# A change to a kernel

A Trainium2 kernel in raw Bass. Each change is traced through the code before it is run; then its result is given, and at the end why.

## The inputs

From the reference program:

~~~python
D_MODEL = 1024
BATCH = 1
SEQ = 512
DEPTH = 1
PLE_DIM = 256
MLA_HEADS = 4
QK_NOPE_DIM = 128
QK_ROPE_DIM = 64
QK_HEAD_DIM = QK_NOPE_DIM + QK_ROPE_DIM
V_HEAD_DIM = 128
Q_LORA_RANK = 256
KV_LORA_RANK = 128
ROPE_THETA = 10000.0
MLA_WIDTH = MLA_HEADS * V_HEAD_DIM
Q_BLOCK = 128
MLSTM_HEADS = 4
MLSTM_HEAD_DIM = 128
MLSTM_WIDTH = MLSTM_HEADS * MLSTM_HEAD_DIM
CONV_WIDTH = 4
CHUNK = 64
D_MIX = MLA_WIDTH + MLSTM_WIDTH
IN_SIZES = (Q_LORA_RANK, KV_LORA_RANK, QK_ROPE_DIM, MLSTM_WIDTH, MLSTM_WIDTH, MLSTM_WIDTH, MLSTM_WIDTH, MLSTM_HEADS, MLSTM_HEADS)
D_IN = sum(IN_SIZES)
D_FF = ((8 * D_MODEL + 3 * 256 - 1) // (3 * 256)) * 256
EPS = 1e-6
DIFF_HEADS = 4
DIFF_HEAD_DIM = 64
DIFF_WIDTH = DIFF_HEADS * 2 * DIFF_HEAD_DIM
FOX_HEADS = 8
FOX_HEAD_DIM = 64
FOX_WIDTH = FOX_HEADS * FOX_HEAD_DIM
MIX_WIDTH = DIFF_WIDTH + FOX_WIDTH
IN_COLS = 3 * DIFF_WIDTH + 3 * FOX_WIDTH + FOX_HEADS
D_FF_2 = 4 * D_MODEL
N_BUCKETS = 32
MAX_DISTANCE = 128
NEG = -1e30
def setup_inputs(seed=0):
    out = dict(first_inputs(seed))
    for name, value in second_inputs(seed + 1).items():
        if name != "x":
            out[name + "_2"] = value
    return out
def setup_inputs(seed=0):
    import zlib
    import numpy as np
    out = dict(_drawn_inputs(seed))
    spreads = {}
    factors = {'q_norm': 4.841,
     'kv_norm': 2.756,
     'conv_b': 14.835,
     'gate_bias_i': 200.0,
     'b_f_2': 48.032,
     'lam_q1_2': 200.0,
     'lam_k1_2': 4.229,
     'lam_q2_2': 120.336,
     'lam_k2_2': 21.592,
     'subln_g_2': 2.743,
     'mlstm_norm': 5.226}
    for name, (base, spread) in spreads.items():
        noise = np.random.default_rng([zlib.crc32(name.encode()), seed]).standard_normal(out[name].shape)
        drawn = base * np.exp(spread * noise) if base else spread * noise
        out[name] = __import__('jax').numpy.asarray(drawn.astype(out[name].dtype))
    for name, factor in factors.items():
        out[name] = (out[name] * factor).astype(out[name].dtype)
    return out
~~~

## The kernel

This version passes the check below. Parts that the changes do not touch are left out, as marked.

~~~python
import math
from contextlib import ExitStack
import numpy as np
import concourse.bass as bass
from concourse import mybir
F32 = mybir.dt.float32
F32R = mybir.dt.float32r
I32 = mybir.dt.int32
ALU = mybir.AluOpType
ACT = mybir.ActivationFunctionType
AXIS_X = mybir.AxisListType.X
P = 128
S = 512
ST = S // P
# ... lines 15 to 17 left out
NEG = -1e30
Q_RANK, KV_RANK, ROPE, NOPE, MLA_V, MLA_H = 256, 128, 64, 128, 128, 4
ML_H, ML_D, ML_W, TAPS = 4, 128, 512, 4
# ... lines 21 to 27 left out
MLA_SCALE = float(np.float32((NOPE + ROPE) ** -0.5))
ML_SCALE = float(np.float32(ML_D ** -0.5))
GATE_F_ROW = 32
DF_H, DF_D, FX_H, FX_D = 4, 64, 8, 64
W2 = 512
FF2 = 4096
HALF2 = FF2 // P // 2
LAMBDA_INIT = 0.8 - 0.6 * math.exp(-0.3 * 0)
# ... lines 36 to 42 stand in the diff
SLAB = 8
PHASES = [("mv", 4), ("gates1", 1), ("mq", 4), ("mk", 4), ("mo0", 1), ("mo1", 1), ("mo2", 1), ("mo3", 1),
# ... lines 45 to 50 left out
GROUP = 4
# ... lines 52 to 55 left out
COLS, NCOLS = {}, 0
for _name, _n in [("attn_pre_norm", 8), ("attn_post_norm", 8), ("ffn_pre_norm", 8), ("ffn_post_norm", 8),
# ... lines 58 to 64 stand in the diff
         + [("attn_post", KD, KD), ("ffn_pre", KD, KD - 1), ("ffn_post", KD, KD), ("pre_2", KD, KD - 1)]
         + [("df", DF_H, 0)]
# ... lines 67 to 75 left out
SPLITS = ([f"mv{t}" for t in range(ST)] + [f"mq{h}" for h in range(4)] + [f"mk{h}" for h in range(4)] + ["r"]
# ... lines 77 to 81 left out
SPLIT_NO = {name: n for n, name in enumerate(SPLITS)}
# ... lines 83 to 102 left out
PROJECTED = ["dq0", "dk0", "dq1", "dk1", "dq2", "dk2", "dq3", "dk3", "fq0", "fk0", "fq1", "fk1", "fq2", "fk2", "fq3", "fk3"]
# ... lines 104 to 113 left out
LAG_HEAD = LAG_PV + ST
LAG_TAIL = {"ml": LAG_PV + 1, "mla": LAG_PV + 1, "df": LAG_PV + 1, "fx": LAG_PV + 1}
# ... lines 116 to 124 stand in the diff
SIN, COS = POS, TURNS
# ... lines 126 to 135 left out
def plan_psum(sem):
    uses, freed = {}, {}
    def use(key, bank, full, free, turns=1, step=0):
# ... lines 139 to 142 left out
    def split(name):
        return (sem.operand_lo, SPLIT_NO[name] + 1)
# ... lines 145 to 164 left out
        for step in range(HEADS[a] * ST + LAG_TAIL[a]):
# ... lines 166 to 217 left out
        use(("first", "glu", i), i, (sem.slab_used, SLAB0["glu"] + GROUP), glu_free(i))
# ... lines 219 to 249 left out
                use(("first", "up", i), (0, 1, 4, 5)[i], (sem.slab_used, SLAB0["up_0"] + GROUP), (sem.relu_done, i + 1))
# ... lines 251 to 259 left out
class Semaphores:
    def __init__(self, new):
# ... lines 262 to 295 left out
        self.operand_hi = new("operand_hi")
        self.operand_lo = new("operand_lo")
        self.out_gate = new("out_gate")
        self.gate_in = new("gate_in")
        self.score_ready = new("score_ready")
# ... lines 301 to 337 left out
        self.bias_row = new("bias_row")
        self.bias_stored = new("bias_stored")
# ... lines 340 to 355 left out
        self.out_summed = new("out_summed")
# ... lines 357 to 362 stand in the diff
        def sb(name, shape, dt):
            return ctx.enter_context(nc.sbuf_tensor(name, shape, dt))
        h_sb = sb("residual", [P, KD, S], F32)
        u_at = nc.sbuf_base
        u_hi, u_lo = sb("u_hi", [P, KD, S], F32R), sb("u_lo", [P, KD, S], F32R)
        arena_at = nc.sbuf_base
# ... lines 369 to 375 stand in the diff
        square = sb("square", [P, 3, P], F32)
        square_r = sb("square_r", [P, 3, P], F32R)
        cols = sb("cols", [P, NCOLS], F32)
        negmax = sb("negmax", [P, NEXP], F32)
        rowsum = sb("rowsum", [P, NEXP], F32)
# ... lines 381 to 391 stand in the diff
        def t(n):
            return tiles[:, n]
        def ar(n):
            return arena[:, n]
        def col(name, n=0):
            return cols[:, COLS[name] + n:COLS[name] + n + 1]
        sem = Semaphores(lambda name: ctx.enter_context(nc.semaphore(name)))
# ... lines 399 to 401 left out
        def full(eng, key, it=0, step=0):
            b, _, (filled, value) = uses[key]
            eng.wait_ge(filled, at(value, it, step))
            return bank[b]
# ... lines 406 to 412 stand in the diff
            start, n = PAIR_START[i // 2], i // 2 * 2 + 2
            if i == 0:
                return probsT[:, part, 0:P].rearrange("p (j q) -> p j q", q=P)
# ... lines 416 to 462 left out
        def _(pool):
            pool.dma_start(cols[:], cols_in).then_inc(sem.cols_loaded, 16)
            pool.dma_start(square[:], square_in).then_inc(sem.square_loaded, 16)
            pool.dma_start(onehot, onehot_in).then_inc(sem.onehot_loaded, 16)
            pool.dma_start(rel_bias, relb_in).then_inc(sem.onehot_loaded, 16)
            def sum_of_squares(name):
                for k in range(1, KD):
                    pool.wait_ge(sem.sq_done, SQ0[name] + k + 1)
                    if k > 1:
# ... lines 472 to 478 stand in the diff
            pool.dma_start(t(POS).bitcast(I32), pos_in.partition_broadcast(P)).then_inc(sem.pos_loaded, 16)
            sum_of_squares("ffn_pre")
            pool.wait_ge(sem.hidden_scaled, KF1)
            for k in range(2):
                pool.dma_start(t(TMP + k), pT_in[k * P:(k + 1) * P, :]).then_inc(sem.p_loaded, 16)
            pool.wait_ge(sem.ple_scaled, KD)
# ... lines 485 to 490 stand in the diff
                nc.gpsimd.tensor_tensor(h_sb[:, k], h_sb[:, k], t(k), ALU.add).then_inc(sem.pool_added, 1)
            pool.wait_ge(sem.bias_loaded, 16)
        @block.tensor
        def _(pe):
# ... lines 495 to 499 left out
            def three(o, ws, xs, first, last):
                pe.matmul(o, ws[0], xs[0], start=first, stop=False)
                pe.matmul(o, ws[0], xs[1], start=False, stop=False)
                return pe.matmul(o, ws[1], xs[0], start=False, stop=last)
# ... lines 504 to 511 left out
            def pair(hi, lo, rows=slice(0, P), cols_=slice(0, S)):
                return arena[rows, hi, cols_], arena[rows, lo, cols_]
# ... lines 514 to 592 left out
            def attention(a, score, values, tail, fill=projection):
                units = HEADS[a] * ST
                for step in range(units + LAG_TAIL[a]):
                    v = step - LAG_PV
                    if 0 <= v < units and v % 2:
# ... lines 598 to 602 left out
                        both, alone = bank[b][:, (i - 1) * P:(i + 1) * P], bank[b][:, i * P:(i + 1) * P]
# ... lines 604 to 625 left out
                    if 0 <= v < units:
# ... lines 627 to 629 left out
                        src = PROB + prob_slot(a, v)
# ... lines 631 to 659 left out
            pe.matmul(claim("bias")[0:DF_H, :], rel_bias, onehot, start=True, stop=True).then_inc(sem.bias_ready, 1)
            def ml_score(n, h, i):
# ... lines 662 to 665 left out
                if i == 0:
# ... lines 667 to 675 stand in the diff
                      True, True).then_inc(sem.score_ready, 1)
            attention("ml", ml_score, lambda h, j: pair(VH + j, VL + j, cols_=slice(h * P, (h + 1) * P)), True)
# ... lines 678 to 683 left out
            pe.wait_ge(sem.operand_lo, SPLIT_NO["cq1"] + 1)
# ... lines 685 to 688 left out
            pe.wait_ge(sem.operand_lo, SPLIT_NO["ckv"] + 1)
            for i in range(ST):
                x = [part[:, 2, i * P:(i + 1) * P] for part in (u_hi, u_lo)]
                three(claim(f"v{i}")[:, :], x, slab(0, slot, 4, S), True, True).then_inc(sem.values_ready, 1)
# ... lines 693 to 700 left out
            def mla_score(n, h, i):
                w = (i + 1) * P
# ... lines 703 to 712 stand in the diff
                pe.wait_ge(sem.mix_lo, heads)
# ... lines 714 to 763 left out
            pe.wait_ge(sem.operand_lo, SPLIT_NO["p1"] + 1)
# ... lines 765 to 778 left out
            def df_score(n, h, i):
                w = (i + 1) * P
                if n == 0:
# ... lines 782 to 797 stand in the diff
                for h in range(DF_H):
                    pe.wait_ge(sem.sq_done, SQ0["df"] + h + 1)
                    for i in range(ST):
                        last = pe.matmul(o[:, h * ST + i:h * ST + i + 1], t(SQ + h % 2)[:, i * P:(i + 1) * P], col("one"), start=True, stop=True)
                    last.then_inc(sem.stat_ready if h == DF_H - 1 else sem.df_stat, 1)
            def df_spreads():
                pe.wait_ge(sem.rstd_done, NORM_NO["df"] + 1)
                for h in range(DF_H):
# ... lines 806 to 809 left out
                    last.then_inc(sem.spread_ready if h == DF_H - 1 else sem.df_spread, 1)
# ... lines 811 to 821 left out
                    df_spreads()
# ... lines 823 to 838 stand in the diff
            for m in range(KD):
                slot, o = arrived("out2b", m // 2), claim(f"ob{m}")
                for k in range(KD // 2):
                    last = three(o[:, :], slab(0, slot, m % 2 * (KD // 2) + k), pair(MIX_HI + 4 + k, MIX_LO + 4 + k), k == 0, k == KD // 2 - 1)
# ... lines 843 to 888 left out
        def _(act):
            def slab_hi(s, it=0, step=0):
# ... lines 891 to 895 left out
                    act.wait_ge(sem.slab_used, at(s - 1, it, step))
# ... lines 897 to 902 stand in the diff
                nc.scalar.activation(roots[:, RSTD0[name]], o[:, 0:ST], ACT.Sqrt, scale=1.0 / width, bias=col(eps)).then_inc(sem.root_done, 1)
            def square_into(name, k, src):
                n = NORM_NO[name]
                if k == 0:
                    if n:
                        act.wait_ge(sem.stat_ready, n)
                    dst = t(SSUM)
                else:
                    if k > 2:
                        act.wait_ge(sem.ssum_done, ADD0[name] + k - 2)
                    dst = t(SQ + k % 2)
                nc.scalar.activation(dst, src, ACT.Square).then_inc(sem.sq_done, 1)
            def pre_hi(r, ready, s, norm=None, gain=None, also=None):
                for k in range(KD):
# ... lines 917 to 919 left out
                    nc.scalar.activation(u_hi[:, k], h_sb[:, k], ACT.Copy, scale=col(gain, k) if gain else 1.0).then_inc(sem.u_hi, 1)
# ... lines 921 to 926 left out
            def rows_of_factors(name):
                nc.scalar.activation(t(RSTD), full(act, ("spread", name))[:, :], ACT.Copy).then_inc(sem.rstd_copied, 1)
# ... lines 929 to 982 left out
            nc.scalar.activation(e_row, e_row, ACT.Exp, scale=-1.0).then_inc(sem.act_step, 1)
            act.wait_ge(sem.act_step, 1)
            nc.scalar.activation(l_row, e_row, ACT.Ln, bias=cols[0:ML_H, COLS["one"]:COLS["one"] + 1]).then_inc(sem.gate_log, 1)
# ... lines 986 to 992 left out
            for n in range(8):
                name, h = ("mq", "mk")[n // 4], n % 4
                slab_hi(SLAB0["mq"] + n + 1)
                if n >= 2:
                    act.wait_ge(sem.operand_lo, SPLIT_NO["mq0"] + n - 1)
                act.wait_ge(sem.conv_in, n + 1)
                nc.scalar.activation(conv_tile(n), conv_input(n), ACT.Identity, scale=col("conv_w", (TAPS - 1) * 8 + n),
                                     bias=col("conv_b", n)).then_inc(sem.conv_start, 1)
                if n:
                    convolved(n - 1)
# ... lines 1003 to 1009 stand in the diff
            nc.scalar.activation(exp_m[:, :], o[:, half:2 * half], ACT.Exp, scale=-1.0).then_inc(sem.gate_cols_done, 1)
            act.wait_ge(sem.gate_cols_done, 1)
            nc.scalar.activation(bias_rows, full(act, "bias")[0:DF_H, :], ACT.Copy).then_inc(sem.bias_row, 1)
            def ml_filled(key):
                if key[:2] == "cq":
                    n = int(key[2])
                    act.wait_ge(sem.rank_copied, n + 1)
                    if n == 0:
                        act.wait_ge(sem.angle_reduced, 1)
                        nc.scalar.activation(t(SIN), t(POS), ACT.Sin, scale=col("sign"))
                        act.wait_ge(sem.angle_abs, 1)
                        nc.scalar.activation(t(COS), t(TURNS), ACT.Sin, scale=-1.0, bias=col("half_pi")).then_inc(sem.rope_tables, 1)
# ... lines 1022 to 1028 stand in the diff
            def ml_exp(n, h, i, j):
                w = (i + 1) * P
# ... lines 1031 to 1033 left out
                nc.scalar.activation(tiles[:, PROB + exp_slot("ml", n, 0), 0:w], o[:, 0:w], ACT.Exp,
                                     bias=neg_m[:, i * ML_H + h:i * ML_H + h + 1]).then_inc(sem.exp_done, 1)
            def normed_head(a, mix, ctx_first):
                def run(step):
# ... lines 1038 to 1044 left out
                    if h is not None:
                        act.wait_ge(sem.head_normed, (0 if a == "ml" else ML_H) + h + 1)
                        nc.scalar.activation(ar(MIX_HI + mix + h), t(TMP + 1), ACT.Copy).then_inc(sem.mix_hi, 1)
                return run
            def ml_ctx(h):
                o = full(act, ("ctx", "ml", h))
# ... lines 1051 to 1056 stand in the diff
            act.wait_ge(sem.head_normed, ML_H - 1)
            act.wait_ge(sem.rank_copied, 3)
            nc.scalar.activation(t(RANK_SQ[2]), t(PROB + 2), ACT.Square).then_inc(sem.sq_done, 1)
# ... lines 1060 to 1066 left out
            for n in range(2):
                operand_hi(f"kpe{n}", arena[n * ROPE:(n + 1) * ROPE, A_KPE_H], tiles[0:ROPE, TMP])
            root("ml3", P)
# ... lines 1070 to 1076 stand in the diff
            def mla_filled(key):
                operand_hi(key, ar(QH + int(key[2])), full(act, key)[:, :], MLA_SCALE)
# ... lines 1079 to 1081 left out
            def plain_head(a, rows):
                def run(step):
                    if a == "mla" and step == 2:
                        act.wait_ge(sem.head_normed, ML_H)
                        nc.scalar.activation(ar(MIX_HI + 4 + ML_H - 1), t(TMP + 1), ACT.Copy).then_inc(sem.mix_hi, 1)
                    h = at_head(a, step, LAG_HEAD)
                    if h is not None:
                        r, tile = rows(h)
                        nc.scalar.activation(arena[r, MIX_HI + tile], full(act, ("ctx", a, h))[r, :], ACT.Copy).then_inc(sem.mix_hi, 1)
                return run
            attention("mla", softmax_exp("mla"), plain_head("mla", lambda h: (slice(0, P), h)), mla_filled)
            def copy_and_square(name, norm, slabs, it):
                for i in range(2):
# ... lines 1095 to 1101 left out
                    nc.scalar.activation(tiles[:, m], o[:, :], ACT.Copy).then_inc(sem.out_copied, 1)
# ... lines 1103 to 1137 left out
            def keep_projection(k):
                for n in range(k + 1 if k else 0, min(k + 2, KD)):
                    act.wait_ge(sem.y_scaled, KD + n + 1)
                    nc.scalar.activation(t(n), full(act, f"proj{n}")[:, :], ACT.Copy).then_inc(sem.proj_done, 1)
            pre_hi(2, lambda k: act.wait_ge(sem.h_done, KD + k + 1), SLAB0["ple"], also=keep_projection)
            def ple(m):
# ... lines 1144 to 1148 left out
                nc.scalar.activation(t(TMP + m % 2), o[:, :], ACT.Sigmoid).then_inc(sem.ple_sigmoid, 1)
# ... lines 1150 to 1157 left out
            slab_hi(SLAB0["dq0"])
# ... lines 1159 to 1168 stand in the diff
            slab_hi(SLAB0["dq1"])
            act.wait_ge(sem.bias_loaded, 16)
            for b in range(DF_H):
                operand_hi(f"bias{b}", bias_tile(0, b), tiles[:, MO + b, 0:BIAS_W])
# ... lines 1173 to 1180 left out
            nc.scalar.activation(e_row, e_row, ACT.Exp, scale=-1.0).then_inc(sem.act_step, 1)
            act.wait_ge(sem.act_step, 2)
            nc.scalar.activation(l_row, e_row, ACT.Ln, bias=cols[0:FX_H, COLS["one"]:COLS["one"] + 1]).then_inc(sem.forget_log, 1)
# ... lines 1184 to 1190 left out
            o = full(act, ("stat", "df"))
# ... lines 1192 to 1198 stand in the diff
                nc.scalar.activation(ar(MIX_HI + h), t(TMP + h % 2), ACT.Copy).then_inc(sem.mix_hi, 1)
            slab_hi(SLAB0["fv"] + 3)
            tokens_hi("fv", VH, "pre_2")
            def fx_filled(key):
# ... lines 1203 to 1206 left out
                nc.scalar.activation(part[:, m], full(act, key)[:, :], ACT.Copy).then_inc(sem.part_kept, 1)
# ... lines 1208 to 1220 left out
            for half in range(2):
                first = KF1 + half * HALF2
# ... lines 1223 to 1256 left out
        def _(dve):
            steps = [0]
            def link(ins):
                steps[0] += 1
                ins.then_inc(sem.dve_step, 1)
# ... lines 1262 to 1266 left out
            def low(dst, src, hi, scale=1.0):
                if isinstance(scale, float) and scale == 1.0:
                    return tt(dst, src, hi.bitcast(F32), ALU.subtract)
                return stt(dst, src, scale, hi.bitcast(F32), ALU.mult, ALU.subtract)
            def slab_lo(s, it=0, step=0):
# ... lines 1272 to 1275 left out
                low(w_lo[:, s % 2], raw[:, s % 2], w_hi[:, s % 2]).then_inc(sem.slab_lo, 1)
# ... lines 1277 to 1282 stand in the diff
                for i in range(ST):
                    split_bank(f"{name}{i}", hi + i, lo + i, rstds[:, RSTD0[norm], i:i + 1] if norm else 1.0)
            def add_square(name, k, it=0, step=0, before=0):
# ... lines 1286 to 1288 left out
                tt(t(SSUM), t(SSUM), t(SQ + k % 2), ALU.add).then_inc(sem.ssum_done, 1)
            def clear_sum(name):
                dve.wait_ge(sem.stat_ready, NORM_NO[name])
                nc.vector.memset(t(SSUM), 0.0).then_inc(sem.ssum_done, 1)
# ... lines 1293 to 1303 left out
            def pre_lo(k, r, s, norm=None, gain=None):
                dve.wait_ge(sem.u_hi, KD * r + k + 1)
                if gain:
                    low(u_lo[:, k], h_sb[:, k], u_hi[:, k], col(gain, k)).then_inc(sem.u_lo, 1)
# ... lines 1308 to 1394 left out
            nc.vector.memset(root_table[:, :], 0.0).then_inc(sem.table_zero, 1)
            dve.wait_ge(sem.cols_loaded, 16)
# ... lines 1397 to 1405 stand in the diff
                pre_lo(k, 0, SLAB0["mv"], "attn_pre", "attn_pre_norm")
            dve.wait_ge(sem.square_loaded, 16)
            nc.vector.tensor_copy(square_r[:, :, :], square[:, :, :]).then_inc(sem.square_cast, 1)
            set_selectors()
# ... lines 1410 to 1414 left out
            rows = slice(0, ML_H)
            f_rows = slice(GATE_F_ROW, GATE_F_ROW + ML_H)
            r, a, l, f = (tiles[rows, PROB + n] for n in range(4))
            m, bm, zero = tiles[rows, TMP], tiles[rows, TMP + 1], tiles[rows, SQ]
# ... lines 1419 to 1423 left out
            nc.vector.tensor_scalar(f, f, cols[rows, c + 1:c + 2], None, ALU.add).then_inc(sem.gate_rows, 1)
            nc.vector.tensor_scalar(r, r, cols[rows, c:c + 1], None, ALU.add).then_inc(sem.gate_rows, 1)
# ... lines 1426 to 1434 left out
            for n in range(8):
# ... lines 1436 to 1443 left out
                for d in range(1, TAPS):
                    ins = stt(acc[:, d:S], o[:, 0:S - d], col("conv_w", (TAPS - 1 - d) * 8 + n), acc[:, d:S], ALU.mult, ALU.add)
                    if d < TAPS - 1:
                        link(ins)
                ins.then_inc(sem.conv_done, 1)
# ... lines 1449 to 1451 left out
            def rank(key):
                n = ("cq0", "cq1", "ckv").index(key)
                tt(t(PROB + n), full(dve, key)[:, :], t(RSTD), ALU.mult).then_inc(sem.rank_copied, 1)
            def ml_taken(key):
                if key[0] == "c":
                    dve.wait_ge(sem.pT_ready, UNIT0["ml"] + ML_H * ST - (key == "cq0"))
                    rank(key)
                elif key[0] == "m":
                    h = int(key[2])
                    z = full(dve, key)
                    dve.wait_ge(sem.operand_lo, SPLIT_NO["mk3"] + 1)
                    tt(t(MO + h), z[:, :], t(RSTD), ALU.mult).then_inc(sem.gate_in, 1)
            dve.wait_ge(sem.gate_log, 1)
            link(stt(f, f, 0.0, l, ALU.min, ALU.subtract))
            link(nc.vector.tensor_tensor_scan(a, zero, f, 0.0, ALU.add, ALU.add))
            tt(r, r, a, ALU.subtract).then_inc(sem.r_done, 1)
# ... lines 1468 to 1474 stand in the diff
            dve.wait_ge(sem.gate_cols_done, 1)
# ... lines 1476 to 1495 left out
            def mix_low(a, h, r, tile, src):
                dve.wait_ge(sem.mix_hi, HEAD0[a] + h + 1)
                low(arena[r, MIX_LO + tile], src, arena[r, MIX_HI + tile]).then_inc(sem.mix_lo, 1)
            def ml_normed(h):
                factor = rstd(f"ml{h}")
# ... lines 1501 to 1507 stand in the diff
                h = at_head("ml", step, LAG_HEAD + 2)
# ... lines 1509 to 1520 left out
                link(nc.vector.tensor_scalar(ang, turns_, col("inv_freq"), None, ALU.mult))
# ... lines 1522 to 1538 left out
            for n in range(2):
                stt(t(PROB + n), t(PROB + n), col("q_norm", n), factor[:, :], ALU.mult, ALU.mult).then_inc(sem.rank_scaled, 1)
            factor = rstd("ckv")
            stt(t(PROB + 2), t(PROB + 2), col("kv_norm"), factor[:, :], ALU.mult, ALU.mult).then_inc(sem.rank_scaled, 1)
# ... lines 1543 to 1545 left out
            dve.wait_ge(sem.mix_lo, ML_H - 1)
# ... lines 1547 to 1549 left out
            tt(tiles[low_rows, TMP + 1], o[high_rows, :], tiles[high_rows, SIN], ALU.mult).then_inc(sem.rope_read, 1)
            dve.wait_ge(sem.rope_read, 1)
            link(tt(tiles[low_rows, TMP], tiles[low_rows, TMP], tiles[low_rows, TMP + 1], ALU.add))
            tt(tiles[low_rows, TMP], tiles[low_rows, TMP], tiles[low_rows, RSTD], ALU.mult).then_inc(sem.rope_added, 1)
# ... lines 1554 to 1556 left out
            for n in range(2):
                o, swapped = full(dve, f"qpe{2 * n}"), full(dve, f"qpe{2 * n + 1}")
                dve.wait_ge(sem.operand_lo, SPLIT_NO["qpe0" if n else "kpe1"] + 1)
                link(tt(t(TMP), o[:, :], t(COS), ALU.mult))
# ... lines 1561 to 1567 stand in the diff
                split_bank(f"kn{h}", A_KH + h, A_KL + h)
            def mla_split(key):
                split_bank(key, QH + int(key[2]), QL + int(key[2]), MLA_SCALE)
# ... lines 1571 to 1654 left out
            def projected(key):
                n = PROJECTED.index(key)
                o = full(dve, key)
                if n:
# ... lines 1659 to 1668 stand in the diff
            projected("dk0")
# ... lines 1670 to 1686 left out
            rows = slice(0, FX_H)
            raw_f = tiles[rows, TMP + 1]
            def df_taken(key):
# ... lines 1690 to 1692 left out
                tt(raw_f, full(dve, key)[rows, :], tiles[rows, RSTD], ALU.mult).then_inc(sem.forget_in, 1)
            def df_split(key):
                if key != "gates2":
# ... lines 1696 to 1707 stand in the diff
            dve.wait_ge(sem.forget_log, 1)
            link(stt(a, f, 0.0, l, ALU.min, ALU.subtract))
# ... lines 1710 to 1716 stand in the diff
                stt(t(TMP + h % 2), kept[:, h], sub_gain[:, 0:1], factor[:, :], ALU.mult, ALU.mult).then_inc(sem.head_normed, 1)
# ... lines 1718 to 1734 left out
            for m in range(KD):
# ... lines 1736 to 1740 left out
                tt(t(m), o[:, :], part[:, m], ALU.add).then_inc(sem.out_summed, 1)
# ... lines 1742 to 1748 left out
            for half in range(2):
                first = KF1 + half * HALF2
# ... lines 1751 to 1807 left out
def pack(i):
# ... lines 1809 to 1813 left out
    swap = np.r_[ROPE // 2:ROPE, 0:ROPE // 2]
# ... lines 1815 to 1848 left out
    for half in range(2):
        first = half * FF2 // 2
        if half == 0:
            slabs += by_group(i["w_up_2"])
            first = GROUP * P
# ... lines 1854 to 1860 left out
def columns(i):
# ... lines 1862 to 1875 left out
    c[:, COLS["eps_down"]] = EPS * DOWN * DOWN
    c[:, COLS["one"]] = 1.0
    n = np.arange(P) % (ROPE // 2)
# ... lines 1879 to 1884 stand in the diff
    d = np.maximum(dist, 1).astype(np.float32)
    large = exact + (np.log(d / np.float32(exact)) / np.float32(math.log(MAX_DISTANCE / exact)) * np.float32(BUCKETS - exact))
    return np.where(dist < exact, dist, np.minimum(large.astype(np.int32), BUCKETS - 1))
def kernel(**inputs):
# ... lines 1889 to 1893 left out
        i[name.removesuffix("_2") + "_2" if name.endswith("_2") else name] = a[0] if name not in ("rel_bias_2",) else a
# ... lines 1895 to 1900 stand in the diff
    square[:, 2] = square[::-1, 0]
# ... lines 1902 to 1911 left out
~~~

## The check

Each version is built for the chip and then run in the instruction-level simulator with its race detector on. The run must end, and the outputs must be finite and agree with the reference within bounds. A version can fail by a data race, a semaphore race, a deadlock, NaN or inf, wrong values, a read of memory that it has not written, or a refusal by the build. The simulator fills memory that was never written with NaN and refuses most reads of bytes that still belong to an earlier tile.

## Change 1, to the kernel above

~~~diff
--- before.py
+++ after.py
@@ -36,7 +36,7 @@
 DF_SCALE = DF_D ** -0.5
 FX_SCALE = FX_D ** -0.5
 BUCKETS, MAX_DISTANCE = 32, 128
-BIAS_W = 3 * P
+BIAS_W = 2 * P
 DOWN = 2.0 ** -32
 CLAMP = 2.0 ** 58
 OVERFLOWS = 2.0 ** 28.5
@@ -58,7 +58,7 @@
                   ("ln_attn_pre_2", 8), ("ln_attn_post_2", 8), ("ln_mlp_pre_2", 8), ("ln_mlp_post_2", 8),
                   ("q_norm", 2), ("kv_norm", 1), ("mlstm_norm", 4), ("subln", 1), ("conv_w", 32), ("conv_b", 8),
                   ("gate_bias", 2), ("b_f_2", 1), ("lam", 4), ("eps", 1), ("eps_down", 1), ("one", 1),
-                  ("inv_freq", 1), ("sign", 1), ("half_pi", 1)]:
+                  ("inv_freq", 1), ("sign", 1), ("half_pi", 1), ("zero", 1), ("pick", 8), ("pick_ml", 4)]:
     COLS[_name] = NCOLS
     NCOLS += _n
 NORMS = ([("attn_pre", KD, KD - 1)] + [(f"ml{h}", 1, 0) for h in range(ML_H - 1)] + [("cq", 2, 0), ("ckv", 1, 0), ("ml3", 1, 0)]
@@ -116,9 +116,25 @@
 DF_SPREAD_BANKS = (0, 1, 2, 7)
 PAIR_START, PAIR_COLS = (0, 3 * P), 11 * P
 MIX_HI, MIX_LO, SET = 0, 8, 16
-QH, QL, KH, KL, VH, VL, ROWS_HI, ROWS_LO, SEL, BIAS = (SET + n for n in (0, 4, 8, 12, 16, 20, 24, 25, 26, 24))
-A_QPE_H, A_QPE_L, A_KH, A_KL, A_KPE_H, A_KPE_L, A_VH, A_VL = (SET + n for n in (8, 10, 12, 16, 20, 21, 22, 26))
+QH, QL, KH, KL, VH, VL, ROWS, SEL, BIAS = (SET + n for n in (0, 4, 8, 12, 16, 20, 24, 26, 12))
+A_QPE, A_KH, A_KL, A_KPE_H, A_KPE_L, A_VH, A_VL = (SET + n for n in (8, 12, 16, 20, 21, 22, 26))
 ARENA = SET + 30
+HALF = P // 2
+def df_tiles(h):
+    first = SET + 6 * (h % 2)
+    return {"q": (first, first + 1), "k": (first + 2, first + 3), "low": (first + 4, first + 5)}
+FX_TILES = [{"q": (40, 41), "one": (42, 43), "k": (44, 45), "low": (12, 13)},
+            {"q": (16, 17), "one": (18, 19), "k": (20, 21), "low": (14, 15)},
+            {"q": (22, 23), "one": (24, 25), "k": (26, 27), "low": (28, 29)},
+            {"q": (40, 41), "one": (42, 43), "k": (44, 45), "low": (30, 31)}]
+def head_rows(j):
+    return slice(j * HALF, (j + 1) * HALF)
+def operand_tiles(key):
+    h = int(key[2])
+    return (df_tiles(h) if key[0] == "d" else FX_TILES[h])[key[1]]
+def low_tiles(key):
+    h = int(key[2])
+    return (df_tiles(h) if key[0] == "d" else FX_TILES[h])["low"]
 PROB, MO, TMP, SSUM, SQ, RSTD, NTILES = 0, 4, 8, 10, 11, 13, 14
 RANK_SQ = (PROB + 3, SQ + 1, MO + 2)
 POS, TURNS = MO, MO + 1
@@ -357,6 +373,11 @@
         self.df_spread = new("df_spread")
         self.df_stat = new("df_stat")
         self.sel_set = new("sel_set")
+        self.bias_near = new("bias_near")
+        self.key_twice = new("key_twice")
+        self.fox_query = new("fox_query")
+        self.fox_key = new("fox_key")
+        self.fox_rows = new("fox_rows")
 def build(nc, xT, pT_in, pos_in, cols_in, square_in, onehot_in, relb_in, stream, out):
     scratch = nc.dram_tensor("bias_rows", [DF_H, S], F32, kind="Internal").ap()
     with ExitStack() as ctx:
@@ -369,7 +390,9 @@
         arena = sb("arena", [P, ARENA, S], F32R)
         part = nc.alloc_sbuf_tensor_at("part", [P, KD, S], F32, offset=u_at + -u_at % 32)
         kept = nc.alloc_sbuf_tensor_at("kept", [P, DF_H, S], F32, offset=arena_at + -arena_at % 32 + (MIX_HI + 4) * S * 4)
+        tiles_at = nc.sbuf_base
         tiles = sb("tiles", [P, NTILES, S], F32)
+        forget_rows = nc.alloc_sbuf_tensor_at("forget_rows", [P, S], F32R, offset=tiles_at + -tiles_at % 32 + SSUM * S * 4)
         probsT = sb("probsT", [P, 2, PAIR_COLS], F32R)
         raw = sb("raw_slab", [P, 2, SLAB * P], F32)
         w_hi, w_lo = sb("w_hi", [P, 2, SLAB * P], F32R), sb("w_lo", [P, 2, SLAB * P], F32R)
@@ -381,11 +404,10 @@
         rowinv = negmax
         rstds = sb("rstds", [P, len(NORMS) + DF_H - 1, ST], F32)
         roots = rstds
-        neg_m, exp_m = sb("neg_m", [P, ML_H * ST], F32), sb("exp_m", [P, ML_H * ST], F32)
-        lam_prod, lam_exp, lam = sb("lam_prod", [P, 2], F32), sb("lam_exp", [P, 2], F32), sb("lam", [P, 1], F32)
-        root_table = sb("root_table", [P, 1], F32)
-        sub_gain = sb("sub_gain", [P, 1], F32)
-        lam_inv = sb("lam_inv", [P, 1], F32)
+        small = sb("small", [P, 2 * ML_H * ST + 8], F32)
+        neg_m, exp_m = small[:, 0:ML_H * ST], small[:, ML_H * ST:2 * ML_H * ST]
+        lam_prod, lam_exp, lam, root_table, sub_gain, lam_inv = (
+            small[:, 2 * ML_H * ST + c:2 * ML_H * ST + c + n] for c, n in ((0, 2), (2, 2), (4, 1), (5, 1), (6, 1), (7, 1)))
         bank = [ctx.enter_context(nc.psum_tensor(f"bank{n}", [P, S], F32)) for n in range(8)]
         ident = square[:, 0]
         ident_r, mask_r, flip_r = (square_r[:, n] for n in range(3))
@@ -406,7 +428,7 @@
         onehot, rel_bias = tiles[64:64 + BUCKETS, PROB], tiles[64:64 + BUCKETS, PROB + 1, 0:DF_H]
         bias_rows = tiles[0:DF_H, SSUM]
         def bias_tile(part, h):
-            flat = arena[:, BIAS:BIAS + 6].rearrange("p t n -> p (t n)")
+            flat = arena[:, BIAS:BIAS + 4].rearrange("p t n -> p (t n)")
             at_ = (part * DF_H + h) * BIAS_W
             return flat[:, at_:at_ + BIAS_W]
         def transposed(part, i):
@@ -472,7 +494,7 @@
                         pool.wait_ge(sem.ssum_done, ADD0[name] + k - 1)
                     nc.gpsimd.tensor_tensor(t(SSUM), t(SSUM), t(SQ + k % 2), ALU.add).then_inc(sem.ssum_done, 1)
             sum_of_squares("attn_pre")
-            pool.wait_ge(sem.bias_row, 1)
+            pool.wait_ge(sem.bias_near, 1)
             pool.dma_start(scratch, bias_rows).then_inc(sem.bias_stored, 16)
             pool.wait_ge(sem.bias_stored, 16)
             pool.wait_ge(sem.head_normed, 1)
@@ -485,6 +507,35 @@
             skewed = bass.AP(tensor=scratch.tensor, offset=scratch.offset, ap=[[1, P], [S, DF_H], [1, BIAS_W]])
             pool.dma_start(tiles[:, MO:MO + DF_H, 0:BIAS_W], skewed).then_inc(sem.bias_loaded, 16)
             sum_of_squares("pre_2")
+            def copy(dst, src):
+                return nc.gpsimd.tensor_copy(dst, src)
+            for h in range(DF_H):
+                pool.wait_ge(sem.operand_lo, SPLIT_NO[f"dk{h}"] + 1)
+                for j in range(2):
+                    own, other = head_rows(j), head_rows(1 - j)
+                    for tile in (df_tiles(h)["k"][j], df_tiles(h)["low"][j]):
+                        last = copy(arena[other, tile], arena[own, tile])
+                last.then_inc(sem.key_twice, 1)
+            def fox_operands(p):
+                pool.wait_ge(sem.operand_hi, SPLIT_NO[f"fq{p}"] + 1)
+                for j in range(2):
+                    own, other = head_rows(j), head_rows(1 - j)
+                    copy(arena[own, FX_TILES[p]["one"][j]], arena[own, FX_TILES[p]["q"][j]])
+                    last = copy(arena[other, FX_TILES[p]["one"][j]], col("pick", 2 * p + j)[other].to_broadcast([HALF, S]))
+                last.then_inc(sem.fox_query, 1)
+                pool.wait_ge(sem.operand_hi, SPLIT_NO[f"fk{p}"] + 1)
+                for j in range(2):
+                    own, other = head_rows(j), head_rows(1 - j)
+                    last = copy(arena[other, FX_TILES[p]["k"][j]], arena[own, FX_TILES[p]["k"][j]])
+                last.then_inc(sem.fox_key, 1)
+            fox_operands(0)
+            fox_operands(1)
+            pool.wait_ge(sem.operand_lo, SPLIT_NO["ncum"] + 1)
+            for h in range(FX_H):
+                other = head_rows(1 - h % 2)
+                copy(arena[other, FX_TILES[h // 2]["low"][h % 2]], forget_rows[other, :]).then_inc(sem.fox_rows, 1)
+            fox_operands(2)
+            fox_operands(3)
             sum_of_squares("mlp_pre_2")
             for k in range(0, KD, 2):
                 pool.wait_ge(sem.y_scaled, 3 * KD + k + 1)
@@ -667,9 +718,7 @@
                     pe.wait_ge(sem.operand_lo, SPLIT_NO["r"] + 1)
                 if n == 0:
                     pe.wait_ge(sem.sel_set, 1)
-                sel = arena[0:ML_H, SEL + h // 4, (h % 4) * P:(h % 4 + 1) * P]
-                pe.matmul(o[:, 0:w], sel, arena[0:ML_H, ROWS_HI, 0:w], start=True, stop=False)
-                pe.matmul(o[:, 0:w], sel, arena[0:ML_H, ROWS_LO, 0:w], start=False, stop=False)
+                pe.matmul(o[:, 0:w], arena[:, SEL, h * P:(h + 1) * P], arena[:, ROWS, 0:w], start=True, stop=False)
                 pe.matmul(o[:, i * P:w], ident_r, mask_r, start=False, stop=True).then_inc(sem.score_ready, 1)
                 o = claim(("score", "ml", n, 1))
                 three(o[:, 0:w], pair(QH + h, QL + h, cols_=slice(i * P, w)), pair(KH + h, KL + h, cols_=slice(0, w)),
@@ -703,10 +752,9 @@
                 o = claim(("score", "mla", n, 0))
                 if i == 0:
                     pe.wait_ge(sem.operand_lo, SPLIT_NO[f"qn{h}"] + 1)
-                rows = slice((h % 2) * ROPE, (h % 2 + 1) * ROPE)
                 three(o[:, 0:w], pair(QH + h, QL + h, cols_=slice(i * P, w)), pair(A_KH + h, A_KL + h, cols_=slice(0, w)), True, False)
-                three(o[:, 0:w], pair(A_QPE_H + h // 2, A_QPE_L + h // 2, rows, slice(i * P, w)),
-                      pair(A_KPE_H, A_KPE_L, rows, slice(0, w)), False, False)
+                for keys in (A_KPE_H, A_KPE_L):
+                    pe.matmul(o[:, 0:w], arena[:, A_QPE + h, i * P:w], arena[:, keys, 0:w], start=False, stop=False)
                 pe.matmul(o[:, i * P:w], ident_r, mask_r, start=False, stop=True).then_inc(sem.score_ready, 1)
             attention("mla", mla_score, lambda h, j: pair(A_VH + j, A_VL + j, cols_=slice(h * P, (h + 1) * P)), False, mla_fill)
             def output_projection(name, norm, heads):
@@ -782,16 +830,16 @@
                     pe.wait_ge(sem.operand_lo, SPLIT_NO["bias3"] + 1)
                 if i == 0:
                     pe.wait_ge(sem.operand_lo, SPLIT_NO[f"dk{h}"] + 1)
+                    pe.wait_ge(sem.key_twice, h + 1)
                 near = min(w, BIAS_W)
                 for j in range(2):
-                    rows = slice(j * DF_D, (j + 1) * DF_D)
                     o = claim(("score", "df", n, j))
-                    three(o[:, 0:w], pair(QH + h, QL + h, rows, slice(i * P, w)), pair(KH + h, KL + h, rows, slice(0, w)), True, False)
-                    for part in range(2):
-                        pe.matmul(o[:, w - near:w], flip_r, bias_tile(part, h)[:, BIAS_W - near:BIAS_W], start=False, stop=False)
-                        for far in range(0, w - near, P):
-                            pe.matmul(o[:, far:far + P], flip_r, bias_tile(part, h)[:, 0:P], start=False, stop=False)
-                    pe.matmul(o[:, i * P:w], ident_r, mask_r, start=False, stop=True).then_inc(sem.score_ready, 1)
+                    queries = arena[:, df_tiles(h)["q"][j], i * P:w]
+                    pe.matmul(o[:, 0:w], queries, arena[:, df_tiles(h)["k"][j], 0:w], start=True, stop=False)
+                    pe.matmul(o[:, 0:w], queries, arena[:, df_tiles(h)["low"][j], 0:w], start=False, stop=False)
+                    pe.matmul(o[:, w - near:w], flip_r, bias_tile(0, h)[:, BIAS_W - near:BIAS_W], start=False, stop=False)
+                    pe.matmul(o[:, w - near:w], flip_r, bias_tile(1, h)[:, BIAS_W - near:BIAS_W], start=False,
+                              stop=True).then_inc(sem.score_ready, 1)
             attention("df", df_score, lambda h, j: pair(VH + j, VL + j, cols_=slice(h * P, (h + 1) * P)), False)
             def df_stats():
                 o = claim(("stat", "df"))
@@ -823,16 +871,14 @@
             def fx_score(n, h, i):
                 w = (i + 1) * P
                 o = claim(("score", "fx", n, 0))
-                if n == 0:
-                    pe.wait_ge(sem.operand_lo, SPLIT_NO["ncum"] + 1)
+                p, j = h // 2, h % 2
                 if i == 0:
-                    pe.wait_ge(sem.operand_lo, SPLIT_NO[f"fk{h // 2}"] + 1)
-                rows = slice((h % 2) * FX_D, (h % 2 + 1) * FX_D)
-                three(o[:, 0:w], pair(QH + h // 2, QL + h // 2, rows, slice(i * P, w)),
-                      pair(KH + h // 2, KL + h // 2, rows, slice(0, w)), True, False)
-                sel = arena[0:FX_H, SEL + h // 4, (h % 4) * P:(h % 4 + 1) * P]
-                pe.matmul(o[:, 0:w], sel, arena[0:FX_H, ROWS_HI, 0:w], start=False, stop=False)
-                pe.matmul(o[:, 0:w], sel, arena[0:FX_H, ROWS_LO, 0:w], start=False, stop=False)
+                    pe.wait_ge(sem.operand_lo, SPLIT_NO[f"fk{p}"] + 1)
+                    pe.wait_ge(sem.fox_key, p + 1)
+                    pe.wait_ge(sem.fox_rows, h + 1)
+                for queries, keys in (("q", "k"), ("one", "low")):
+                    pe.matmul(o[:, 0:w], arena[:, FX_TILES[p][queries][j], i * P:w], arena[:, FX_TILES[p][keys][j], 0:w],
+                              start=queries == "q", stop=False)
                 pe.matmul(o[:, i * P:w], ident_r, mask_r, start=False, stop=True).then_inc(sem.score_ready, 1)
             attention("fx", fx_score, lambda h, j: pair(VH + j, VL + j, cols_=slice(h // 2 * P, (h // 2 + 1) * P)), False, fx_fill)
             pe.wait_ge(sem.mix_lo, 20)
@@ -897,6 +943,11 @@
                 nc.scalar.activation(w_hi[:, s % 2], raw[:, s % 2], ACT.Copy).then_inc(sem.slab_hi, 1)
             def operand_hi(name, dst, src, scale=1.0):
                 nc.scalar.activation(dst, src, ACT.Copy, scale=scale).then_inc(sem.operand_hi, 1)
+            def stacked_hi(name, pair_, src, scale=1.0):
+                for j in range(2):
+                    own = head_rows(j)
+                    ins = nc.scalar.activation(arena[own, pair_[j]], src[own, :], ACT.Copy, scale=scale)
+                ins.then_inc(sem.operand_hi, 1)
             def root(name, width, eps="eps"):
                 n = NORM_NO[name]
                 o = full(act, ("stat", name))
@@ -1003,7 +1054,7 @@
             convolved(7)
             slab_hi(SLAB0["mo1"])
             act.wait_ge(sem.r_done, 1)
-            operand_hi("r", arena[0:ML_H, ROWS_HI], tiles[0:ML_H, PROB])
+            operand_hi("r", arena[0:ML_H, ROWS], tiles[0:ML_H, PROB])
             o = full(act, "gate_cols")
             half = ML_H * ST
             nc.scalar.activation(neg_m[:, :], o[:, 0:half], ACT.Copy, scale=-1.0)
@@ -1022,7 +1073,6 @@
                         act.wait_ge(sem.pT_ready, UNIT0["ml"] + ML_H * ST)
                     nc.scalar.activation(t(RANK_SQ[n]), t(PROB + n), ACT.Square).then_inc(sem.sq_done, 1)
                 elif key == "mo3":
-                    act.wait_ge(sem.bias_stored, 16)
                     for h in range(ML_H):
                         act.wait_ge(sem.gate_in, h + 1)
                         nc.scalar.activation(t(MO + h), t(MO + h), ACT.Sigmoid).then_inc(sem.out_gate, 1)
@@ -1051,6 +1101,8 @@
                 if h >= 2:
                     act.wait_ge(sem.mix_lo, HEAD0["ml"] + h - 1)
                 nc.scalar.activation(t(SQ + h % 2), o[:, :], ACT.Copy)
+                if h == 0:
+                    act.wait_ge(sem.bias_stored, 16)
                 square_into(f"ml{h}", 0, o[:, :])
             attention("ml", ml_exp, normed_head("ml", 4, ml_ctx), ml_filled)
             slab_hi(SLAB0["uqpe"])
@@ -1070,7 +1122,7 @@
             slab_hi(SLAB0["ukv"])
             for n in range(2):
                 act.wait_ge(sem.rope_added, 2 + n)
-                operand_hi(f"qpe{n}", ar(A_QPE_H + n), t(TMP), MLA_SCALE)
+                stacked_hi(f"qpe{n}", (A_QPE + 2 * n, A_QPE + 2 * n + 1), t(TMP), MLA_SCALE)
             tokens_hi("v", A_VH)
             for h in range(MLA_H):
                 operand_hi(f"kn{h}", ar(A_KH + h), full(act, f"kn{h}")[:, :])
@@ -1159,10 +1211,10 @@
             tokens_hi("dv", VH, "pre_2")
             rows_of_factors("pre_2")
             def projected_hi(key):
-                n, h = PROJECTED.index(key), int(key[2])
+                n = PROJECTED.index(key)
                 scale = {"dq": DF_SCALE, "fq": FX_SCALE}.get(key[:2], 1.0)
                 act.wait_ge(sem.projected, n + 1)
-                operand_hi(key, ar((QH if key[1] == "q" else KH) + h), t(TMP), scale)
+                stacked_hi(key, operand_tiles(key), t(TMP), scale)
             projected_hi("dq0")
             slab_hi(SLAB0["dk0"])
             projected_hi("dk0")
@@ -1192,7 +1244,8 @@
             all_roots = roots[:, RSTD0["df"]:RSTD0["df"] + DF_H].rearrange("p h n -> p (h n)")
             nc.scalar.activation(all_roots, o[:, 0:DF_H * ST], ACT.Sqrt, scale=1.0 / P, bias=col("eps_down")).then_inc(sem.root_done, 1)
             act.wait_ge(sem.forget_cum, 1)
-            operand_hi("ncum", arena[0:FX_H, ROWS_HI], tiles[0:FX_H, PROB + 3])
+            nc.scalar.activation(forget_rows[0:FX_H, :], tiles[0:FX_H, PROB + 3], ACT.Copy)
+            operand_hi("ncum", forget_rows[HALF:HALF + FX_H, :], tiles[0:FX_H, PROB + 3])
             slab_hi(SLAB0["fv"] + 2)
             for h in range(DF_H):
                 act.wait_ge(sem.head_normed, ML_H + h + 1)
@@ -1277,6 +1330,12 @@
             def operand_lo(name, dst, src, hi, scale=1.0):
                 dve.wait_ge(sem.operand_hi, SPLIT_NO[name] + 1)
                 low(dst, src, hi, scale).then_inc(sem.operand_lo, 1)
+            def stacked_lo(name, hi, lo, src, scale, swap):
+                dve.wait_ge(sem.operand_hi, SPLIT_NO[name] + 1)
+                for j in range(2):
+                    own = head_rows(j)
+                    ins = low(arena[head_rows(1 - j) if swap else own, lo[j]], src[own, :], arena[own, hi[j]], scale)
+                ins.then_inc(sem.operand_lo, 1)
             def split_bank(name, hi, lo, scale=1.0):
                 operand_lo(name, ar(lo), bank[uses[name][0]][:, :], ar(hi), scale)
             def tokens_lo(name, hi, lo, norm=None):
@@ -1397,9 +1456,9 @@
             c = COLS["lam"]
             tt(lam_prod[0:DF_D, :], cols[0:DF_D, c:c + 2], cols[0:DF_D, c + 2:c + 4], ALU.mult).then_inc(sem.lambda_product, 1)
             def set_selectors():
-                for h in range(FX_H):
-                    ins = nc.vector.tensor_copy(arena[0:FX_H, SEL + h // 4, (h % 4) * P:(h % 4 + 1) * P],
-                                                square[0:FX_H, 0, h:h + 1].to_broadcast([FX_H, P]))
+                nc.vector.tensor_copy(ar(ROWS), col("zero").to_broadcast([P, S]))
+                for h in range(ML_H):
+                    ins = nc.vector.tensor_copy(arena[:, SEL, h * P:(h + 1) * P], col("pick_ml", h).to_broadcast([P, P]))
                 ins.then_inc(sem.sel_set, 1)
             slab_lo(-1)
             for k in range(KD):
@@ -1468,7 +1527,7 @@
             dve.wait_ge(sem.r_done, 1)
             link(nc.vector.tensor_tensor_scan(m, r, r, 0.0, ALU.max, ALU.max))
             tt(bm, m, a, ALU.add).then_inc(sem.gate_scanned, 1)
-            operand_lo("r", arena[rows, ROWS_LO], r, arena[rows, ROWS_HI])
+            operand_lo("r", arena[GATE_F_ROW:GATE_F_ROW + ML_H, ROWS], r, arena[rows, ROWS])
             ml_taken("mo0")
             slab_lo(SLAB0["mo1"])
             ml_taken("mo1")
@@ -1501,7 +1560,13 @@
                 link(stt(t(TMP), t(SQ + h % 2), col("mlstm_norm", h), factor[:, :], ALU.mult, ALU.mult))
                 dve.wait_ge(sem.out_gate, h + 1)
                 tt(t(TMP + 1), t(TMP), t(MO + h), ALU.mult).then_inc(sem.head_normed, 1)
+            def near_bias():
+                dve.wait_ge(sem.bias_row, 1)
+                nc.vector.tensor_scalar(bias_rows[:, 0:BIAS_W], bias_rows[:, 0:BIAS_W], bias_rows[:, S - 1:S], None, ALU.subtract)
+                nc.vector.memset(bias_rows[:, BIAS_W:S - 1], NEG).then_inc(sem.bias_near, 1)
             def ml_head(step):
+                if step == 0:
+                    near_bias()
                 if step == ML_H * ST + 1:
                     dve.wait_ge(sem.head_normed, 2)
                     rotary_angles()
@@ -1561,7 +1626,8 @@
                 tt(t(TMP + 1), swapped[:, :], t(SIN), ALU.mult).then_inc(sem.rope_read, 1)
                 dve.wait_ge(sem.rope_read, 2 + n)
                 tt(t(TMP), t(TMP), t(TMP + 1), ALU.add).then_inc(sem.rope_added, 1)
-                operand_lo(f"qpe{n}", ar(A_QPE_L + n), t(TMP), ar(A_QPE_H + n), MLA_SCALE)
+                both = (A_QPE + 2 * n, A_QPE + 2 * n + 1)
+                stacked_lo(f"qpe{n}", both, both, t(TMP), MLA_SCALE, swap=True)
             slab_lo(SLAB0["ukv"])
             tokens_lo("v", A_VH, A_VL)
             for h in range(MLA_H):
@@ -1659,10 +1725,9 @@
                     dve.wait_ge(sem.operand_lo, SPLIT_NO[PROJECTED[n - 1]] + 1)
                 tt(t(TMP), o[:, :], t(RSTD), ALU.mult).then_inc(sem.projected, 1)
             def projected_lo(key):
-                n, h = PROJECTED.index(key), int(key[2])
                 scale = {"dq": DF_SCALE, "fq": FX_SCALE}.get(key[:2], 1.0)
-                hi, lo = (QH, QL) if key[1] == "q" else (KH, KL)
-                operand_lo(key, ar(lo + h), t(TMP), ar(hi + h), scale)
+                queries = key[1] == "q"
+                stacked_lo(key, operand_tiles(key), operand_tiles(key) if queries else low_tiles(key), t(TMP), scale, swap=queries)
             projected("dq0")
             projected_lo("dq0")
             slab_lo(SLAB0["dk0"])
@@ -1696,12 +1761,11 @@
                     projected_lo(key)
             attention("df", softmax("df", differential), row_maxima("df"), df_head, df_taken, df_split)
             dve.wait_ge(sem.ctx_ready, UNIT0["fx"] // 2)
-            set_selectors()
             a, l, f, zero = tiles[rows, PROB + 1], tiles[rows, PROB + 2], tiles[rows, PROB + 3], tiles[rows, SSUM]
             c = COLS["b_f_2"]
             dve.wait_ge(sem.forget_in, 1)
             nc.vector.tensor_scalar(f, raw_f, cols[rows, c:c + 1], None, ALU.add).then_inc(sem.forget_row, 1)
-            nc.vector.memset(zero, 0.0)
+            nc.vector.memset(t(SSUM), 0.0)
             slab_lo(SLAB0["fv"])
             dve.wait_ge(sem.forget_row, 1)
             stt(a, f, -1.0, f, ALU.mult, ALU.max).then_inc(sem.forget_abs, 1)
@@ -1710,7 +1774,9 @@
             nc.vector.tensor_tensor_scan(f, zero, a, 0.0, ALU.add, ALU.subtract).then_inc(sem.forget_cum, 1)
             slab_lo(SLAB0["fv"] + 1)
             inverse_root("df")
-            operand_lo("ncum", arena[rows, ROWS_LO], f, arena[rows, ROWS_HI])
+            dve.wait_ge(sem.operand_hi, SPLIT_NO["ncum"] + 1)
+            low(forget_rows[GATE_F_ROW:GATE_F_ROW + FX_H, :], f, forget_rows[rows, :])
+            low(forget_rows[HALF + GATE_F_ROW:HALF + GATE_F_ROW + FX_H, :], f, forget_rows[rows, :]).then_inc(sem.operand_lo, 1)
             slab_lo(SLAB0["fv"] + 2)
             def df_normed(h):
                 factor = full(dve, ("spread", f"df{h}"))
@@ -1879,6 +1945,10 @@
     c[:, COLS["inv_freq"]] = np.float32(10000.0) ** (-(2 * n).astype(np.float32) / np.float32(ROPE))
     c[:, COLS["sign"]] = np.where(np.arange(P) % ROPE < ROPE // 2, -1.0, 1.0)
     c[:, COLS["half_pi"]] = math.pi / 2
+    for h in range(FX_H):
+        c[h::GATE_F_ROW, COLS["pick"] + h] = 1.0
+    for h in range(ML_H):
+        c[h, COLS["pick_ml"] + h] = c[GATE_F_ROW + h, COLS["pick_ml"] + h] = 1.0
     return c
 def bucket_of(dist):
     exact = BUCKETS // 2
@@ -1895,6 +1965,7 @@
     far = np.arange(S)[None, :]
     dist = BIAS_W - 1 - far
     onehot = ((bucket_of(np.maximum(dist, 0)) == np.arange(BUCKETS)[:, None]) & (dist >= 0)).astype(np.float32)
+    onehot[BUCKETS - 1, S - 1] = 1.0
     square = np.zeros((P, 3, P), np.float32)
     square[:, 0] = np.eye(P, dtype=np.float32)
     square[:, 1] = np.triu(np.full((P, P), NEG, np.float32), 1)
~~~

### Trace

**Step 1. Hunks in order.**
- `BIAS_W` goes from 384 to 256.
- `cols` gains `zero`, `pick`, `pick_ml`.
- Arena map: `ROWS`=40, `SEL`=42, `BIAS`=28, `A_QPE`=24..27; `df_tiles` 16..27; `FX_TILES`.
- Five new semaphores, among them `bias_near`.
- `forget_rows` (F32R) aliases `tiles[:, SSUM]`; the small tensors merge into `small`.
- `bias_tile` spans 4 tiles.
- Pool: the store waits on `bias_near`; new cross-partition copies for df and fx.
- PE: the ml, mla, df and fx scores use 128-row stacked operands.
- ACT: `stacked_hi`; "r" goes into `ROWS`; the `bias_stored` wait moves to `ml_ctx`; "ncum" goes into `forget_rows`.
- DVE: `stacked_lo`, a new `set_selectors`, `near_bias`, the full `memset` of `t(SSUM)`, two `low` calls into `forget_rows`.
- Host: pick columns, `onehot[31, 511] = 1`.

**Step 2. Sizes.** `bias_tile` needs 2·4·256 = 2048 columns, and 4 tiles of 512 hold 2048. It occupies tiles 28..31, clear of `df_tiles` (16..27) and of `VH`=32..35 and `VL`=36..39. The highest FX tile is 45 and `ARENA` is 46. `cols` grows by 13 columns, 52 bytes per partition. No index leaves its tensor.

**Step 3. `near_bias`, values.** The first instruction is `tensor_scalar(bias_rows[:, 0:256], ..., bias_rows[:, 511:512], subtract)` and the second is `memset(bias_rows[:, 256:511], NEG).then_inc(sem.bias_near, 1)`. The skewed load reads `scratch[h, p + c]` with p ≤ 127 and c ≤ 255, so at most column 382. After the flip, query row q gets index 127 − q + c, and dist = 255 − index.
- For c = 128 + q, dist is 0, the diagonal.
- Larger c gives index ≥ 256, which holds NEG, so the removed mask matmul is replaced.
- Keys further back have dist ≥ 129, the last bucket, whose bias was subtracted from the whole row; softmax ignores that shift.

The values agree with the old form.

**Step 4. `near_bias`, ordering.** Is the subtract's write to columns 0:256 complete when `pool.dma_start(scratch, bias_rows)` reads them? The pool waits on `bias_near` ≥ 1, raised by the memset alone. The two DVE instructions touch disjoint columns, so they have no hazard between them. The Trainium skill, "PSUM — Partial Sum Buffer", states that the VectorE queue is strict FIFO and that an increment attached to an engine instruction fires on its completion. It does not state that a later instruction's completion implies the earlier write has landed. The printed passing code has this last-increment form in `set_selectors` and for `neg_m`/`exp_m`, which shows intent but is no proof. The point stays open at low weight.

**Step 5. The moved `bias_stored` wait.** `bias_rows` lies in `t(SSUM)`. ACT next writes it in `square_into("ml0", 0, ...)`, and `act.wait_ge(sem.bias_stored, 16)` now stands directly before that. `near_bias` runs at DVE step 0 and needs only `bias_row`, raised before ACT's attention loop. There is no cycle, and the overwrite is closed by that wait. The wait removed from "mo3" guarded `t(MO + h)`, which the store does not touch.

**Step 6. `ROWS` for ml.** `set_selectors` writes all 128 rows of tile 40 with zeros on DVE, early. ACT later writes `arena[0:4, ROWS]` after `act.wait_ge(sem.r_done, 1)`. `r_done` comes from a much later DVE instruction, behind several `link` waits. DVE writes rows 32:36 after `operand_hi`. PE waits on `sel_set` and on `operand_lo` for "r". `pick_ml` selects rows h and 32 + h, which gives hi + lo. Every row read is written.

**Step 7. mla.** Tile `A_QPE + 2n + j` gets hi in `head_rows(j)` and lo in the other half. The `kpe{n}` loop writes the key into both halves of `A_KPE_H`. The sum is (hi + lo)·kH + (hi + lo)·kL, which is right for head h = 2n + j. Tiles 24..27 lie below `A_KH`=28, so nothing overlaps.

**Step 8. df pool copies.** After `operand_lo` for `dk{h}`, four copies move 64 rows to the other half of four different tiles; no copy reads what another copy wrote. The sets alternate by `h % 2`. Head 2 rewrites tiles 16..21, which head 0's scores read. The projection bank for `dq2` fills on PE, and the lines that place the fills among the scores are left out. The pool writes for h = 2 follow `dk2`'s `operand_lo`, so they inherit the same order.

**Step 9. fx pool copies.** `fox_operands(p)` waits on `operand_hi` for `fq{p}` and then for `fk{p}`.
- `fox_query` is never waited on in the printed lines. PE waits on `fox_key` ≥ p + 1, raised by a later pool copy.
- The Trainium skill, "GPSIMD Engine Reference", warns that consecutive Pool instructions are no barrier between cores. Each core still works in order, and an instruction completes only when all eight cores signal. For j = 1 the last `fox_key` copy writes rows 0:64 only, while the `one` tiles are written in both halves by earlier copies.
- The order therefore rests on a later instruction's increment, as in step 4.

**Step 10. fx set reuse.** Set 3 reuses tiles 40..45 of set 0. ACT writes `fq3` only after `sem.projected`, which follows a PE fill whose place in the PE order is not printed. The pool's reads of set 0 (`q`, `k`) precede `fox_key` 1, which PE waits on before the scores of head 0. If the `fq3` fill follows the scores of head 1, both the PE reads and the pool reads are ordered before the overwrite. Set 0's `low` tiles 12, 13 and set 1's 14, 15 are `MIX_LO + 4..7`, which `mix_low` for fx writes later. Head h writes half-rows of tile 12 + h//2.
- Heads 0 and 1 write tile 12, which is read by the scores of head 0 only, and those precede its context.
- Heads 2 and 3 write tile 13 (scores of head 1); heads 4 to 7 write tiles 14 and 15 (scores of heads 2 and 3).

All of these scores come earlier on PE.

**Step 11. `forget_rows`.** `nc.vector.memset(t(SSUM), 0.0)` writes all 128 rows under the name `tiles`. The name `forget_rows` is written only in rows 0:8 and 64:72 (ACT) and rows 32:40 and 96:104 (DVE). The pool then reads `forget_rows[other, :]`: for h = 0, `other` is rows 64:128; for h = 1, rows 0:64. Of each 64 rows, 16 were written as `forget_rows`. The other 48 rows, 72:96 and 104:128 for h = 0, were last written by the memset as `tiles`. The simulator refuses most reads of bytes that still belong to an earlier tile. No printed line writes those rows under the new name, and the name is new, so no left-out line can. The copy for h = 0 is such a read on every schedule.

**Step 12. Ordering around step 11.** ACT's writes follow `forget_cum`, raised by the scan that reads `zero`, so that overwrite is ordered. The pool waits on `operand_lo` for "ncum". The values would be right: zeros meet zero pick entries, and rows h and 32 + h of each half are selected. The fault lies only in ownership of the bytes.

**Step 13. Legality.** The pool copies are SBUF to SBUF. The DVE `low` inputs start in the same quadrant; the outputs start at 0, 32, 64 or 96. Whether the builder accepts a 64-row partition shift on GpSimd, the Trainium skill does not say.

**Step 14. Weighing.** The races of steps 4 and 9 are possible only, and the fill order of steps 8 and 10 is unseen. The read in step 11 is certain once the fx preparation is reached. The forecast is a refused read at the first `copy(..., forget_rows[other, :])`, of bytes still belonging to `tiles`.

Verdict before the run: it reads memory that it has not written, or goes out of bounds (chance of passing: 17 in 100).

### Result

The version read memory that it had not written, or went out of bounds.

~~~text
RuntimeError: Attempt to read data for sbuf tensor forget_rows_51 (id: 13) accessed memory that's potentially conflicting with
  - tiles (line 385, 
~~~

## Why change 1 failed

Another version passed the same check. Against the failing version:

~~~diff
--- before.py
+++ after.py
@@ -1761,11 +1761,11 @@
                     projected_lo(key)
             attention("df", softmax("df", differential), row_maxima("df"), df_head, df_taken, df_split)
             dve.wait_ge(sem.ctx_ready, UNIT0["fx"] // 2)
-            a, l, f, zero = tiles[rows, PROB + 1], tiles[rows, PROB + 2], tiles[rows, PROB + 3], tiles[rows, SSUM]
+            a, l, f, zero = tiles[rows, PROB + 1], tiles[rows, PROB + 2], tiles[rows, PROB + 3], forget_rows[rows, :].bitcast(F32)
             c = COLS["b_f_2"]
             dve.wait_ge(sem.forget_in, 1)
             nc.vector.tensor_scalar(f, raw_f, cols[rows, c:c + 1], None, ALU.add).then_inc(sem.forget_row, 1)
-            nc.vector.memset(t(SSUM), 0.0)
+            nc.vector.tensor_copy(forget_rows[:, :], col("zero").to_broadcast([P, S]))
             slab_lo(SLAB0["fv"])
             dve.wait_ge(sem.forget_row, 1)
             stt(a, f, -1.0, f, ALU.mult, ALU.max).then_inc(sem.forget_abs, 1)
~~~

`forget_rows` is allocated over the bytes of `tiles[:, SSUM]`. The deciding rule is the check's own, confirmed by the message: most reads under one tensor's name of bytes last written under another's are refused.

`nc.vector.memset(t(SSUM), 0.0)` writes all 128 rows as `tiles`. ACT then writes rows 0:8 and 64:72 as `forget_rows`, and DVE rows 32:40 and 96:104. The pool's `copy(..., forget_rows[other, :])` reads 64 rows, of which 16 carry the new name. For h = 0 it reads rows 64:128, and rows 72:96 and 104:128 (48 rows) still belong to `tiles`. The message names both tensors but no instruction; this copy is likely the read, since the other printed reads of `forget_rows` cover rows 0:8, which ACT wrote.

The repair replaces the memset with `tensor_copy(forget_rows[:, :], col("zero").to_broadcast([P, S]))`, so all 128 rows are written under the name that is read. It also points `zero` at `forget_rows[rows, :].bitcast(F32)`; otherwise the scan would meet the same refusal in reverse (not run).

The repair puts the same zeros into the same bytes at the same place in DVE's stream, so by the code only the checker objects: a chip would read zeros in both versions (not run).

The trace in hindsight. Step 11 decided it; its row counts (16 written, 48 not) recount correctly.

Step 5 is false in one sentence: the wait removed from "mo3" "guarded `t(MO + h)`". `bias_stored` marks the store that reads `bias_rows` in `tiles[0:DF_H, SSUM]`, so the wait protected `t(SSUM)` against ACT's later `square_into`.

Steps 8 and 10 rested on the unprinted order of PE fills, and step 10's "tile 12 + h//2" on unprinted fx row mapping.

No second fault was named. The passing version keeps the lines doubted in steps 4, 8, 9, 10 and 13: the build accepts the GpSimd partition shift and the simulator reports no race. That settles nothing about the chip.

To carry over. When a change adds a tensor aliased over another's bytes, list the rows written under the new name and compare them with the rows of every read under that name. A clear done through the old name does not count for the simulator, and reads left on the old name need the same check.
